# A change to a kernel

A Trainium2 kernel in Tile. Each change is traced through the code before it is run; then its result is given, and at the end why.

## The inputs

From the reference program:

~~~python
D_MODEL = 2048
BATCH = 1
SEQ = 256
DEPTH = 1
HEAD_DIM = 64
N_HEADS_SWA = 16
N_KV_SWA = 2
N_HEADS_FOX = 16
WINDOW = 128
BLOCK = 128
D_FF = 5632
CONV_WIDTH = 3
EPS = 1e-6
D_SWA = N_HEADS_SWA * HEAD_DIM
D_KV_SWA = N_KV_SWA * HEAD_DIM
D_FOX = N_HEADS_FOX * HEAD_DIM
D_MIX = D_SWA + D_FOX
D_IN = D_SWA + 2 * D_KV_SWA + 3 * D_FOX + N_HEADS_FOX
kernel_name = "hymba_swa_sink_fox_alibi_convffn"
_drawn_inputs = setup_inputs
def setup_inputs(seed: int = 0) -> dict:
    key = jax.random.key(seed)
    ks = jax.random.split(key, 17)
    f32 = jnp.float32
    nrm = lambda k, shape, s: jax.random.normal(k, shape, f32) * s
    gain = lambda k, n: 1.0 + 0.05 * jax.random.normal(k, (DEPTH, n), f32)
    return {
        "x": jax.random.normal(ks[0], (BATCH, SEQ, D_MODEL), f32),
        "pre_mix_g": gain(ks[1], D_MODEL),
        "w_in": nrm(ks[2], (DEPTH, D_MODEL, D_IN), D_MODEL ** -0.5),
        "b_forget": 2.0 + 0.5 * jax.random.normal(ks[3], (DEPTH, N_HEADS_FOX), f32),
        "sinks": nrm(ks[4], (DEPTH, N_HEADS_SWA), 1.0),
        "grp_swa_g": gain(ks[5], D_SWA),
        "grp_fox_g": gain(ks[6], D_FOX),
        "w_out": nrm(ks[7], (DEPTH, D_MIX, D_MODEL), D_MIX ** -0.5),
        "post_mix_g": gain(ks[8], D_MODEL),
        "pre_ffn_g": gain(ks[9], D_MODEL),
        "w_up": nrm(ks[10], (DEPTH, D_MODEL, 2 * D_FF), D_MODEL ** -0.5),
        "conv_w": nrm(ks[11], (DEPTH, CONV_WIDTH, 2 * D_FF), CONV_WIDTH ** -0.5),
        "conv_b": nrm(ks[12], (DEPTH, 2 * D_FF), 0.02),
        "w_down": nrm(ks[13], (DEPTH, D_FF, D_MODEL), D_FF ** -0.5),
        "post_ffn_g": gain(ks[14], D_MODEL),
    }
def setup_inputs(seed=0):
    import zlib
    import numpy as np
    out = dict(_drawn_inputs(seed))
    spreads = {}
    factors = {'conv_b': 3.541}
    for name, (base, spread) in spreads.items():
        noise = np.random.default_rng([zlib.crc32(name.encode()), seed]).standard_normal(out[name].shape)
        drawn = base * np.exp(spread * noise) if base else spread * noise
        out[name] = __import__('jax').numpy.asarray(drawn.astype(out[name].dtype))
    for name, factor in factors.items():
        out[name] = (out[name] * factor).astype(out[name].dtype)
    return out
~~~

## The kernel

This version passes the check below. Parts that the changes do not touch are left out, as marked.

~~~python
from contextlib import ExitStack
import concourse.bass as bass
import concourse.tile as tile
from concourse import mybir
from concourse._compat import with_exitstack
from concourse.masks import make_identity
F32 = mybir.dt.float32
F32R = mybir.dt.float32r
BF16 = mybir.dt.bfloat16
AF = mybir.ActivationFunctionType
ALU = mybir.AluOpType
AX = mybir.AxisListType
PSUM = bass.MemoryType.PSUM
DRAM = bass.MemoryType.DRAM
P = 128
S = 256
D = 2048
DFF = 5632
H = 16
KT = D // P
EPS = 1e-6
NEG = -1e30
FHALF = 22
HOLD = 6
SEVENS = (((0, 0, 1, 1, 2, 2), (0,) * 11), ((0, 0, 1, 1, 2), (0, 1, 2)))
STORED = ((0, 2, 10), (0, 0, 1), (0, 0, 3), (0, 0, 5), (1, 0, 1), (1, 0, 3), (1, 2, 0), (1, 2, 1), (1, 2, 2))
SUMS = (0, 768, 1536, 2304, None, 3328)
LOW = (14, 4, 4, 4)
ROOM = 112
@with_exitstack
def hybrid_layer(ctx: ExitStack, tc: tile.TileContext, x, pre_mix_g, w_in, b_forget, sinks,
# ... lines 32 to 35 left out
    xf, of = x[0], out[0]
    w_in, w_out, w_up, w_down = w_in[0], w_out[0], w_up[0], w_down[0]
    conv_w = conv_w[0]
    const = ctx.enter_context(tc.tile_pool(name="const", bufs=1))
    main = ctx.enter_context(tc.tile_pool(name="main", bufs=1))
    wp = ctx.enter_context(tc.tile_pool(name="wp", bufs=4))
    small = ctx.enter_context(tc.tile_pool(name="small", bufs=4))
    ps = ctx.enter_context(tc.tile_pool(name="ps", bufs=1, space=PSUM))
    small.tile([P, ROOM], F32, tag="room", bufs=1, name="room")
    ctx.enter_context(tc.manual_schedule(engines={mybir.EngineType.PE}))
    def bank(tag="acc"):
        return ps.tile([P, 512], F32, tag=tag, bufs=4, name="bank_" + tag)
    now, todo = [0], {}
    def tick():
        now[0] += 1
        for f in todo.pop(now[0], []):
            f()
    def later(n, f):
        todo.setdefault(now[0] + n, []).append(f)
    UNIT = 1024
    WB = 5
    loaded_last = [None]
    def w_load(src, a, c, pin=False, raw=None, after=False):
        if raw is None:
            raw = wp.tile([P, UNIT], F32, tag="raw", bufs=5, name="raw")
        i = sp.dma_start(raw[:, :a * c].rearrange("p (a c) -> p a c", a=a), src)
        before, loaded_last[0] = loaded_last[0], i
        if after:
            behind(i, before)
        if pin:
            tc.keep_in_program_order(i)
        return raw, a, c
    unit, period = [0], [2]
    def w_parts(n, keep=None, held=True):
        if keep and keep[0] is None:
            return keep[1]
        if keep:
            hi, lo = [keep[0].tile([P, UNIT], F32R, tag="h" + x, bufs=keep[1], name="w" + x)
                      for x in ("hi", "lo")]
            return hi[:, :n], lo[:, :n]
        pair = wp.tile([P, 2 * UNIT + 128], F32R, tag="pair", bufs=WB, name="wpair")
# ... lines 77 to 79 left out
        hi, lo = held or (0, 0)
        return pair[:, hi:hi + n], pair[:, UNIT + lo:UNIT + lo + n]
    def w_high(unit, keep=None, held=True):
        raw, a, c = unit
        n = a * c
        hi, lo = w_parts(n, keep, held)
        act.copy(hi, raw[:, :n])
        def low():
            dve.tensor_tensor(lo, raw[:, :n], hi.bitcast(F32), op=ALU.subtract)
        return [x.rearrange("p (a c) -> p a c", a=a) for x in (hi, lo)], low
    def w_split(unit, pin=False, keep=None, begun=None, between=None,
                held=True):
        raw, a, c = unit
        n = a * c
        hi, lo = begun or w_parts(n, keep, held)
# ... lines 95 to 106 left out
    def w_unit(src, a, c, keep=None):
        return w_split(w_load(src, a, c), keep=keep, held=False)
    def w_rows(w, k0, a, c0, c):
        return w[k0 * P:(k0 + a) * P, c0:c0 + c].rearrange("(a p) c -> p a c", p=P)
    ident = const.tile([P, P], F32, tag="ident", name="ident")
    make_identity(nc, ident)
    ones = const.tile([P, P], F32, tag="ones", name="ones")
    pool.memset(ones, 1.0)
    mhalf = const.tile([P, 16], F32, tag="mhalf", name="mhalf")[:, 0:1]
    pool.memset(mhalf, -0.5)
    gpre = const.tile([16, P], F32, tag="gpre", name="gpre")
    act.dma_start(gpre, pre_mix_g.rearrange("o (a p) -> (o a) p", p=P))
    const.tile([P, 112], F32, tag="room", name="room")
    x_in = main.tile([P, 2, D], F32, tag="x", name="x_in")
    xv = xf.rearrange("(t p) c -> p t c", p=P)
    first = [[], []]
    head = wp.tile([P, UNIT], F32, tag="raw", bufs=5, name="raw")
    for i in range(2):
        cs = slice(i * 256, (i + 1) * 256)
# ... lines 126 to 131 left out
    def first_load(c):
        cs = slice(c * 512, (c + 1) * 512)
        tc.keep_in_program_order(sp.dma_start(x_in[:, :, cs], xv[:, :, cs]))
        for i, c0 in enumerate((1024, 0)):
            first[i].append(w_load(w_rows(w_in, c * 4, 4, c0, 256), 4, 256, True))
    first_load(1)
    junk = main.tile([P, 512], BF16, tag="junk", bufs=1, name="junk")
    dve.memset(junk, 0.0)
    warm = bank()
    def warm_up(n):
        for i in range(n):
            pe.matmul(warm, junk[:, 0:P], junk, start=True, stop=True)
    warm_up(6)
    gcol = const.tile([P, 48], F32, tag="gcol", name="gcol")
# ... lines 146 to 148 left out
    def rstd_of(ssq, n, out_tag):
        v = small.tile([P, 1], F32, tag="rv", name="rv")
        dve.tensor_scalar(v, ssq, 1.0 / n, EPS, op0=ALU.mult, op1=ALU.add)
        r = small.tile([P, 1], F32, tag=out_tag, bufs=2, name=out_tag)
        pool.tensor_tensor(r, v, mhalf, op=ALU.pow)
        return r
    hT = main.tile([P, KT, 512], F32R, tag="hT", name="hT")
    def to_T(srcs, t0, n, g0, pin=False):
        for part in range(2):
            for kt, tb in srcs:
                hi = hT[:, kt, t0:t0 + n]
                gk = gcol[:, g0 + kt:g0 + kt + 1]
                if part == 0:
                    i = act.activation(hi, tb, AF.Copy, scale=gk)
                else:
                    i = dve.scalar_tensor_tensor(hT[:, kt, 256 + t0:256 + t0 + n], tb, gk,
                                                 hi.bitcast(F32), op0=ALU.mult, op1=ALU.subtract)
                if pin:
                    tc.keep_in_program_order(i)
    def diag_of(r):
        dg = small.tile([P, P], F32, tag="diag", bufs=2, name="diag")
        dve.tensor_scalar(dg, ident, r, None, op0=ALU.mult)
        return dg
    def row_of(dgs, bk):
        for t, dg in enumerate(dgs):
            pe.matmul(bk[:, t * P:(t + 1) * P], ones, dg, start=True, stop=True)
        return bk[:, 0:256]
    def unit_T(parts, u, banks, ticks=True, halves=False):
        hi, lo = parts
        def high(a):
            kt = u * 4 + a
            for m, b in enumerate(banks):
                pe.matmul(b, hi[:, a, m * P:(m + 1) * P], hT[:, kt, 0:512], start=(kt == 0),
                          stop=(kt == KT - 1))
        def low(a):
            for m, b in enumerate(banks):
                pe.matmul(b[:, 256:512], lo[:, a, m * P:(m + 1) * P],
                          hT[:, u * 4 + a, 0:256], start=False, stop=False)
# ... lines 187 to 202 left out
        def get(u):
            if u not in parts:
                parts[u] = w_split(w_load(w_rows(w, u * 4, 4, c0, 256), 4, 256))
            return parts[u]
        def high(u):
            hi = get(u)[0]
            for a in range(4):
                kt = u * 4 + a
                for m, b in enumerate(banks):
                    pe.matmul(b, hi[:, a, m * P:(m + 1) * P], hT[:, kt, 0:512], start=(kt == 0),
                              stop=(last == (0, kt)))
        def low(u):
            lo = get(u)[1]
            for a in range(4):
                for m, b in enumerate(banks):
                    pe.matmul(b[:, 256:512], lo[:, a, m * P:(m + 1) * P],
                              hT[:, u * 4 + a, 0:256], start=False,
                              stop=(last == (1, u * 4 + a)))
# ... lines 221 to 224 left out
    LONG = ((0, 1), (0, 1, 2, 3), (2, 3))
# ... lines 226 to 228 left out
        def get(u):
            if u not in parts:
                parts[u] = w_split(w_load(w_rows(w, u * 4, 4, c0, 256), 4, 256),
                                   held=(16, 80 if parts or runs[0] else 120))
            return parts[u]
# ... lines 234 to 247 left out
    LATE = ((), (0,), (0, 1), (1, 2, 3), (2, 3))
    def both(x, n):
        return x.unsqueeze(1).to_broadcast([P, 2, n])
    def mm3(b, lhs, t, hi, lo, cols, first, last):
        h, l = lhs[:, t * P:(t + 1) * P], lhs[:, 256 + t * P:256 + (t + 1) * P]
        for i, (a, r) in enumerate(((h, hi), (h, lo), (l, hi))):
            pe.matmul(b, a, r[:, cols], start=(first and i == 0), stop=(last and i == 2))
    def behind(made, first):
        tc.add_manual_dep(
            made.ins, first.ins.name,
            mybir.DependencyInfo(mybir.DependencyClass.NoSync, mybir.DependencyReason.DATA),
            reason="order")
    def split(hi, lo, src):
        high = act.copy(hi, src)
        dve.tensor_tensor(lo, src, hi.bitcast(F32), op=ALU.subtract)
        return high
    with tc.tile_pool(name="mixp", bufs=1) as mp:
        oT = [mp.tile([P, 512], F32R, tag="oT", bufs=16, name=f"oT{j}") for j in range(16)]
        sqs = mp.tile([P, 2, S], F32, tag="sqs", name="sqs")
        att = tc.tile_pool(name="att", bufs=1)
        ap = att.__enter__()
        rpre, dpre = [], []
        sqx = [small.tile([P, 4], F32, tag=f"sqx{t}", bufs=1, name=f"sqx{t}") for t in range(2)]
        def x_part(c, k2s, tag="att"):
            srcs = []
            for k2 in k2s:
                for j in range(2):
                    if tag == "acc" or j == 0:
                        tb = bank(tag)
                    kt = c * 4 + k2 * 2 + j
                    for t in range(2):
                        pe.transpose(tb[:, j * 256 + t * P:j * 256 + (t + 1) * P],
                                     x_in[:, t, kt * P:(kt + 1) * P], ident)
                    srcs.append((kt, tb[:, j * 256:(j + 1) * 256]))
            to_T(srcs, 0, 256, 0, True)
        squares = [(c, t) for c in range(4) for t in range(2)]
        def x_square(n):
            for _ in range(n):
                c, t = squares.pop(0)
                tc.keep_in_program_order(
                    act.activation(junk, x_in[:, t, c * 512:(c + 1) * 512], AF.Square,
                                   accum_out=sqx[t][:, c:c + 1]))
        scr = main.tile([P, 2 * D], F32, tag="y", name="scr")
        rowk, rowq, dist, u0, u1 = (scr[:, i * 256:(i + 1) * 256] for i in range(5))
        rot = [0]
        def scratch():
            rot[0] += 1
            i = 6 + rot[0] % 10
            return scr[:, i * 256:(i + 1) * 256]
        def rows_pre():
            rb = row_of(dpre, bank("att"))
            dve.tensor_copy(rowk, rb)
            act.activation(rowq, rb, AF.Copy, scale=0.125)
        begun = w_parts(UNIT)
        tc.keep_in_program_order(dve.tensor_copy(begun[0][:, 0:512], head[:, 0:512]))
# ... lines 303 to 306 left out
        for u in range(4):
            if u:
                parts = w_split(first[0][u], True)
            else:
                parts = w_split(first[0][u], True, begun=begun,
                                between=lambda: x_part(0, (1,), "acc"))
            if u < 2:
                first_load(u + 2)
            unit_T(parts, u, bkv, False, u == 0)
            if u:
                x_square((2, 3, 2)[u - 1])
            parts = w_split(first[1][u], True)
            if u == 0:
                x_square(1)
            if u < 3:
                x_part(u + 1, (0, 1))
            else:
                for t in range(2):
                    st = small.tile([P, 1], F32, tag="st", name="st")
# ... lines 326 to 330 left out
        gst = const.tile([32, P], F32, tag="gpre", name="gst")
# ... lines 332 to 334 left out
        bfb = const.tile([P, H], F32, tag="bfb", name="bfb")
        sp.dma_start(bfb, b_forget[0].partition_broadcast(P))
        snk = const.tile([P, H], F32, tag="snk", name="snk")
        sp.dma_start(snk, sinks[0].partition_broadcast(P))
        nsnk = const.tile([P, H], F32, tag="nsnk", name="nsnk")
        pool.tensor_scalar(nsnk, snk, -1.0, None, op0=ALU.mult)
        def gains():
            gb2 = bank("att")
            pe.transpose(gb2[:, :32], gst, ident[:32, :32])
            dve.tensor_copy(gcol[:, 16:48], gb2[:, :32])
        later(9, gains)
        pool.iota(dist, pattern=[[-1, 256]], base=P, channel_multiplier=1,
                  allow_small_or_imprecise_dtypes=True)
        pool.affine_select(out=dist, in_=dist, compare_op=ALU.is_ge, fill=-NEG, base=P,
                           pattern=[[-1, 256]], channel_multiplier=1)
        pool.affine_select(out=dist, in_=dist, compare_op=ALU.is_ge, fill=-NEG, base=-1,
                           pattern=[[1, 256]], channel_multiplier=-1)
        for u, base in ((u0, 0), (u1, -P)):
            pool.memset(u, 1.0)
            pool.affine_select(out=u, in_=u, compare_op=ALU.is_ge, fill=0.0, base=base,
                               pattern=[[1, 256]], channel_multiplier=-1)
        vpa = ap.tile([P, 2, 2, P], F32R, tag="vpa", name="vpa")
        vpb = main.tile([P, 2, 2, 8, P], F32R, tag="x", name="vpb")
        NK = 3
        keys = ap.tile([P, 2 * NK, S], F32R, tag="keys", name="keys")
        khi, klo = ([keys[:, i + n, :] for i in range(NK)] for n in (0, NK))
        halves = slice(0, 64), slice(64, 128)
        c_dram = tc.dram_tile([H, S], F32, name="c_dram")
        def evac_sum(b, dst, row):
            c = scratch()
            act.copy(c, b[:, 256:512])
            dve.tensor_tensor(dst, b[:, 0:256], c, op=ALU.add)
            pool.tensor_tensor(dst, dst, row, op=ALU.mult)
        def q_pair(b):
            q = scratch()
            evac_sum(b, q, rowq)
            qh = ap.tile([P, 256], F32R, tag="qh", bufs=6, name="qh")
            ql = ap.tile([P, 256], F32R, tag="ql", bufs=6, name="ql")
            split(qh, ql, q)
            return qh, ql
        def k_pair(b, i):
            k = scratch()
            evac_sum(b, k, rowk)
            split(khi[i], klo[i], k)
        tiles = (1, slice(0, 256)), (0, slice(256, 384))
        def attend(j, q, ki, values, table, h0, sink, at):
            qh, ql = q
            kh, kl = khi[ki], klo[ki]
            st = {}
            def scores():
                p = st["p"]
                sb = [bank("att") for _ in range(2)]
                passes = ((qh, kh), (ql, kh), (qh, kl))
                for cs, t, nk in ((slice(0, 256), 1, 256), (slice(256, 384), 0, P)):
                    for n, (a, b) in enumerate(passes):
                        for e, r in enumerate(halves):
                            pe.matmul(sb[e][:, cs], a[r, t * P:(t + 1) * P], b[r, 0:nk],
                                      start=(n == 0), stop=(n == 2))
                nm = small.tile([P, 2, 2], F32, tag="nm", name="nm")
                for t, cs in tiles:
                    for e in range(2):
                        dve.tensor_tensor_reduce(
                            p[:, e, cs], sb[e][:, cs], p[:, e, cs], -1.0,
                            nsnk[:, h0 + e:h0 + e + 1] if sink else -NEG,
                            ALU.add, ALU.min, nm[:, t, e:e + 1])
                rs = small.tile([P, 2, 2], F32, tag="rs", name="rs")
                if sink:
                    es = small.tile([P, 2, 2], F32, tag="es", name="es")
# ... lines 403 to 405 left out
                for t, cs in tiles:
                    for e in range(2):
                        act.activation(p[:, e, cs], p[:, e, cs], AF.Exp, bias=nm[:, t, e:e + 1],
                                       scale=-1.0, accum_out=rs[:, t, e:e + 1])
                if sink:
                    dve.tensor_tensor(rs, rs, es, op=ALU.add)
                dve.reciprocal(rs, rs)
                for t, cs in tiles:
                    for e in range(2):
                        dve.tensor_scalar(p[:, e, cs], p[:, e, cs], rs[:, t, e:e + 1], None,
                                          op0=ALU.mult)
            def transposes():
                p = st["p"]
                st["h"] = ap.tile([P, 2, 384], F32R, tag="ph", name="ph")
                st["l"] = ap.tile([P, 2, 384], F32R, tag="pl", name="pl")
                for e in range(2):
                    pb = bank("att")
                    for i, c in enumerate((256, 0, P)):
                        pe.transpose(pb[:, i * P:(i + 1) * P], p[:, e, c:c + P], ident)
                    split(st["h"][:, e, :], st["l"][:, e, :], pb[:, :384])
            def pv():
                ph, pl = st["h"], st["l"]
                o = bank("att")
                ov = o.rearrange("p (e q) -> p e q", e=2)
                passes = ((0, ph), (0, pl)) if sink else ((0, ph), (1, ph), (0, pl))
                for n, (hl, p) in enumerate(passes):
                    pe.matmul(ov, values(hl, 0), p[:, :, 0:256], start=(n == 0), stop=False)
                for n, (hl, p) in enumerate(passes):
                    pe.matmul(ov[:, :, P:256], values(hl, 1), p[:, :, 256:384], start=False,
                              stop=(n == len(passes) - 1))
                sq = ap.tile([P, 256], F32, tag="sqo", bufs=1, name="sqo")
                if sink:
                    half = ap.tile([64, 512], F32, tag="half", bufs=1, name="half")
                    act.copy(half, o[64:128, :])
                    ob = scratch()
                    for e in range(2):
                        cs = slice(e * 256, (e + 1) * 256)
                        dve.tensor_tensor(ob[e * 64:(e + 1) * 64, :], o[0:64, cs], half[:, cs],
                                          op=ALU.add)
                    g = gcol[:, 32 + j:33 + j]
                    hi, lo = oT[j][:, 0:256], oT[j][:, 256:512]
                    act.activation(hi, ob, AF.Copy, scale=g)
                    act.activation(sq, ob, AF.Square)
                    dve.scalar_tensor_tensor(lo, ob, g, hi.bitcast(F32), op0=ALU.mult,
                                             op1=ALU.subtract)
                for e in () if sink else range(2):
                    r = slice(e * 64, (e + 1) * 64)
                    g = gcol[r, 32 + j:33 + j]
                    hi, lo = oT[j][r, 0:256], oT[j][r, 256:512]
                    act.activation(hi, ov[r, e, :], AF.Copy, scale=g)
                    act.activation(sq[r, :], ov[r, e, :], AF.Square)
                    dve.scalar_tensor_tensor(lo, ov[r, e, :], g, hi.bitcast(F32), op0=ALU.mult,
                                             op1=ALU.subtract)
                acc = sqs[:, j // 8, :]
                if j % 8 == 0:
                    pool.tensor_copy(acc, sq)
                else:
                    pool.tensor_tensor(acc, acc, sq, op=ALU.add)
            def tables():
                st["p"] = ap.tile([P, 2, 384], F32, tag="p", bufs=2, name="p")
                table(st["p"])
            for n, f in zip((max(at[0] - 3, 1),) + at, (tables, scores, transposes, pv)):
                later(n, f)
        def swa_pair(p, q, at):
            def table(t):
                for e in range(2):
                    slope = 2.0 ** (-8.0 * (2 * p + e + 1) / H)
                    pool.tensor_scalar(t[:, e, 0:256], dist, -slope, None, op0=ALU.mult)
                    pool.tensor_scalar(t[:, e, 256:384], dist[:, P:256], -slope, None,
                                       op0=ALU.mult)
            attend(p, q, p // 4, lambda hl, t: vpa[:, t, p // 4, :], table, 2 * p, True, at)
        cq = ap.tile([P, 2, H], F32, tag="cq", name="cq")
        def fox_pair(p, q, ki, at):
            def table(t):
                cb = ap.tile([P, 2, 256], F32, tag="cb", bufs=2, name="cb")
                sp.dma_start(cb.rearrange("p e k -> p (e k)"),
                             c_dram[2 * p:2 * p + 2, :].rearrange("e k -> (e k)")
                             .partition_broadcast(P))
                for e in range(2):
                    h = 2 * p + e
                    pool.tensor_scalar(t[:, e, 0:256], cb[:, e, :], -1.0, cq[:, 1, h:h + 1],
                                       op0=ALU.mult, op1=ALU.add)
                    pool.tensor_scalar(t[:, e, 256:384], cb[:, e, 0:P], -1.0, cq[:, 0, h:h + 1],
                                       op0=ALU.mult, op1=ALU.add)
                v = t[:, :, P:384]
                pool.affine_select(out=v, in_=v, compare_op=ALU.is_ge, fill=NEG, base=0,
                                   pattern=[[0, 4], [-1, P]], channel_multiplier=1)
            attend(8 + p, q, ki, lambda hl, t: vpb[:, hl, t, p, :], table, 2 * p, False, at)
        def stages(n, m):
            return n, n + 4 + 4 * m, n + 8 + 4 * m
        def kv_a():
            k32 = scratch()
            evac_sum(bkv[0], k32, rowk)
            ksw = scratch()
            sp.dma_start(ksw[64:128, :], k32[0:64, :])
            sp.dma_start(ksw[0:64, :], k32[64:128, :])
            for i, (e_src, o_src) in enumerate(((k32, ksw), (ksw, k32))):
                for r, src in zip(halves, (e_src, o_src)):
                    split(khi[i][r, :], klo[i][r, :], src[r, :])
            v32 = scratch()
            evac_sum(bkv[1], v32, rowk)
            def v_T():
                vb = bank("att")
                for t in range(2):
                    pe.transpose(vb[:, t * P:(t + 1) * P], v32[:, t * P:(t + 1) * P], ident)
                vv = vb[:, :256].rearrange("p (t k d) -> p t k d", t=2, k=2)
                split(vpa[:, :, :, 0:64], vpa[:, :, :, 64:128], vv)
            later(3, v_T)
        kv_a()
# ... lines 515 to 522 left out
        z = ap.tile([P, 2, H], F32, tag="z", name="z")
        for p0, npair, cols in ((0, 3, 384), (3, 3, 384), (6, 2, 272)):
            b2 = [bank(), bank()]
            c0 = 3328 + p0 * P
            per = 3 if cols == 272 else 2
            for k0 in range(0, KT, per):
                na = min(per, KT - k0)
                hi, lo = w_unit(w_rows(w_in, k0, na, c0, cols), na, cols)
                for a in range(na):
                    kt = k0 + a
                    for t, b in enumerate(b2):
                        mm3(b[:, :cols], hT[:, kt, 0:512], t, hi[:, a, :], lo[:, a, :],
                            slice(0, cols), kt == 0, kt == KT - 1)
                    if kt % 4 != 0:
                        tick()
            for t, b in enumerate(b2):
                bv = b[:, :npair * P].rearrange("p (j c) -> p j c", c=P)
                vh, vl = vpb[:, 0, t, p0:p0 + npair, :], vpb[:, 1, t, p0:p0 + npair, :]
                act.activation(vh, bv, AF.Copy, scale=rpre[t])
                dve.scalar_tensor_tensor(vl, bv, rpre[t], vh.bitcast(F32), op0=ALU.mult,
                                         op1=ALU.subtract)
                if cols == 272:
                    dve.scalar_tensor_tensor(z[:, t, :], b[:, 256:272], rpre[t], bfb,
                                             op0=ALU.mult, op1=ALU.add)
        az = ap.tile([P, 2, H], F32, tag="az", name="az")
        act.activation(az, z, AF.Abs)
        act.activation(az, az, AF.Exp, scale=-1.0)
        act.activation(az, az, AF.Ln, bias=1.0)
        lf = ap.tile([P, 2, H], F32, tag="lf", name="lf")
        dve.scalar_tensor_tensor(lf, z, 0.0, az, op0=ALU.min, op1=ALU.subtract)
        def cumsum():
            cb0 = bank("att")
            pe.matmul(cb0[:H, 0:256], lf[:, 0, :], u0, start=True, stop=False)
            pe.matmul(cb0[:H, 0:256], lf[:, 1, :], u1, start=False, stop=True)
            cT = scr[0:H, 1280:1536]
            dve.tensor_copy(cT, cb0[:H, 0:256])
            sp.dma_start(c_dram, cT)
            cb1 = bank("att")
            pe.matmul(cb1[:, 0:H], u0[:, 0:P], lf[:, 0, :], start=True, stop=True)
            pe.matmul(cb1[:, H:2 * H], u0[:, P:256], lf[:, 0, :], start=True, stop=False)
            pe.matmul(cb1[:, H:2 * H], u1[:, P:256], lf[:, 1, :], start=False, stop=True)
            dve.tensor_copy(cq, cb1[:, 0:2 * H].rearrange("p (t h) -> p t h", t=2))
        later(7, cumsum)
        def group_rstd(i, into):
            gbk = bank("att")
            for t in range(2):
                pe.matmul(gbk[:, t:t + 1], sqs[:, i, t * P:(t + 1) * P], ones[:, 0:1],
                          start=True, stop=True)
            for t in range(2):
                into.append(rstd_of(gbk[:, t:t + 1], 1024, f"rg{i}{t}"))
        rstd_a, rstd_b = [], []
        later(18, lambda: group_rstd(0, rstd_a))
        for g in range(4):
            bq = [bank(), bank()]
# ... lines 577 to 580 left out
            for m in range(2):
                ki = (2 * g + m + 2) % NK
                k_pair(bk[m], ki)
                fox_pair(2 * g + m, qs[m], ki, stages(5, m))
        later(stages(5, 1)[2] + 5, lambda: group_rstd(1, rstd_b))
        mix_sb = main.tile([P, 2, D], F32, tag="y", name="mix_sb")
        mix = [[mix_sb[:, t, n * 512:(n + 1) * 512] for n in range(4)] for t in range(2)]
        def out_half(half, evac, chunks):
            for n in chunks:
                b2 = [bank(), bank()]
                for u in range(4):
                    hi, lo = w_unit(w_rows(w_out, half * 8 + u * 2, 2, n * 512, 512), 2, 512)
                    for a in range(2):
                        k = u * 2 + a
                        for t in range(2):
                            mm3(b2[t], oT[half * 8 + k], t, hi[:, a, :], lo[:, a, :],
                                slice(0, 512), k == 0, k == 7)
                        tick()
                for t, b in enumerate(b2):
                    evac(t, n, b)
        def evac_a(t, n, b):
            act.activation(mix[t][n], b, AF.Copy, scale=rstd_a[t])
        out_half(0, evac_a, range(4))
        att.__exit__(None, None, None)
        hold = tc.tile_pool(name="hold", bufs=1)
        hp = hold.__enter__()
        gbc = hp.tile([P, D], F32, tag="gbc", name="gbc_mix")
        sp.dma_start(gbc, post_mix_g[0].partition_broadcast(P))
        x_sb = main.tile([P, 2, D], F32, tag="x", name="x_sb")
        for t in range(2):
            sp.dma_start(x_sb[:, t, :], xf[t * P:(t + 1) * P, :])
        msq = [small.tile([P, 5], F32, tag=f"msq{t}", bufs=1, name=f"msq{t}") for t in range(2)]
        def evac_b(t, n, b, h=None):
            i, cs = (n, slice(0, 512)) if h is None else (4 if h else n,
                                                          slice(h * 256, h * 256 + 256))
            m = mix[t][n][:, cs]
            dve.scalar_tensor_tensor(m, b[:, cs], rstd_b[t], m, op0=ALU.mult, op1=ALU.add)
            act.activation(junk[:, cs], m, AF.Square, accum_out=msq[t][:, i:i + 1])
            pool.tensor_tensor(m, m, gbc[:, n * 512:(n + 1) * 512][:, cs], op=ALU.mult)
        out_half(1, evac_b, range(2))
        hT2 = main.tile([P, KT, 512], F32R, tag="hT", name="hT2")
        hT = hT2
        dffn, rmix = [], []
        sq2 = [small.tile([P, 4], F32, tag=f"sqm{t}", bufs=1, name=f"sqm{t}") for t in range(2)]
        def mix_rstd(t):
            st = small.tile([P, 1], F32, tag="st", name="st_m")
            dve.tensor_reduce(st, msq[t][:, 0:4 + t], axis=AX.X, op=ALU.add)
            rmix.append(rstd_of(st, D, f"rmix{t}"))
        def residual(t, n):
            xs = x_sb[:, t, n * 512:(n + 1) * 512]
            dve.scalar_tensor_tensor(xs, mix[t][n], rmix[t], xs, op0=ALU.mult, op1=ALU.add)
        def turn(t, n):
            tb = bank("att")
            for j in range(4):
                c = n * 512 + j * P
                pe.transpose(tb[:, j * P:(j + 1) * P], x_sb[:, t, c:c + P], ident)
            kts = [(n * 4 + j, tb[:, j * P:(j + 1) * P]) for j in range(4)]
            def high():
                for kt, b in kts:
                    act.activation(hT[:, kt, t * P:(t + 1) * P], b, AF.Copy,
                                   scale=gcol[:, 16 + kt:17 + kt])
            def low(some=slice(0, 4)):
                for kt, b in kts[some]:
                    dve.scalar_tensor_tensor(hT[:, kt, 256 + t * P:256 + (t + 1) * P], b,
                                             gcol[:, 16 + kt:17 + kt],
                                             hT[:, kt, t * P:(t + 1) * P].bitcast(F32),
                                             op0=ALU.mult, op1=ALU.subtract)
            return high, low
        def x_squares(t):
            for n in range(4):
                act.activation(junk, x_sb[:, t, n * 512:(n + 1) * 512], AF.Square,
                               accum_out=sq2[t][:, n:n + 1])
        def out_cols(n, t, cs):
            b = bank()
            for k, hi, lo in kept[n]:
                mm3(b[:, cs], oT[8 + k], t, hi, lo, cs, k == 0, k == 7)
            return b
# ... lines 658 to 675 left out
        def gate_unit(u):
            (hi, lo), low = w_high(w_load(w_rows(w_up, u * 4, 4, 0, 256), 4, 256))
            gate.extend((hi[:, i, :], lo[:, i, :]) for i in range(4))
            return low
# ... lines 680 to 707 left out
    with tc.tile_pool(name="ffn", bufs=1) as fp:
        cst = fp.tile([P, 512], F32, tag="s", name="cst")[0:88, :].rearrange("p (k c) -> p k c", k=4)
# ... lines 710 to 712 left out
        cw = fp.tile([P, 4, 88], F32, tag="cw", name="cw")
        rowf = fp.tile([P, 256], F32, tag="rowf", name="rowf")
        def ffn_tables():
            for t in range(2):
                st2 = small.tile([P, 1], F32, tag="st", name="st_x")
                dve.tensor_reduce(st2, sq2[t], axis=AX.X, op=ALU.add)
                dffn.append(diag_of(rstd_of(st2, D, f"rffn{t}")))
            def rows():
                cbk = bank("att")
                for k in range(4):
                    pe.transpose(cbk[:, k * 88:(k + 1) * 88], cst[:, k, :], ident[:88, :88])
                dve.tensor_copy(cw.rearrange("p k c -> p (k c)"), cbk[:, :352])
                dve.tensor_copy(rowf, row_of(dffn, bank("att")))
            return rows
        NU = 2
        ubuf = [fp.tile([P, 2, 258], F32, tag=f"u{i}", name=f"u{i}") for i in range(NU)]
        for u in ubuf:
            pool.memset(u[:, :, 0:2], 0.0)
        fp.tile([P, 16], F32, tag="gap", name="gap")
        cnt = [0]
        x_dram = tc.dram_tile([2 * P, D], F32, name="x_dram")
        def rows_of(b):
            u = ubuf[cnt[0] % NU]
            cnt[0] += 1
            if type(b) is list:
                for m, x in enumerate(b):
                    c = fp.tile([P, 256], F32, tag="cs", bufs=1, name="cs")
# ... lines 740 to 746 left out
        def conv(u, ch, y):
            act.activation(y, u[:, 2:258], AF.Identity, bias=cw[:, 3, ch:ch + 1],
                           scale=cw[:, 2, ch:ch + 1])
            dve.scalar_tensor_tensor(y, u[:, 1:257], cw[:, 1, ch:ch + 1], y, op0=ALU.mult,
                                     op1=ALU.add)
            dve.scalar_tensor_tensor(y, u[:, 0:256], cw[:, 0, ch:ch + 1], y, op0=ALU.mult,
                                     op1=ALU.add)
            return y
# ... lines 755 to 762 left out
                def load(j=j, b=b):
                    b.append(room())
                    for a in range(2):
                        tc.keep_in_program_order(
                            sp.dma_start(b[0][:, 2 * a:2 * a + 2, :], src[:, a, :, j]))
                def add(b=b):
                    x = b[0]
                    for y, p, q in ((x[:, 0:2], x[:, 0:2], x[:, 1:4:2]),
                                    (x[:, 3], x[:, 3], x[:, 0]), (x[:, 2], x[:, 2], x[:, 3])):
                        tc.keep_in_program_order(dve.tensor_tensor(y, p, q, op=ALU.add))
                def store(j=j, b=b):
                    tc.keep_in_program_order(sp.dma_start(t[:, :, j], b[0]))
# ... lines 775 to 779 left out
            def v(x, t):
                return x.rearrange("p (h t c) -> p h t c", h=2, t=2)[:, :, t, :]
            def each(kts):
                for kt in kts:
                    for m, b in enumerate(banks):
                        yield kt, b, slice(m * P, (m + 1) * P)
            def gate_high(t, *kts):
                for kt, b, ms in each(range(*kts)):
                    pe.matmul(v(b, t), gate[kt][0][:, ms], v(hT[:, kt, 0:512], t),
                              start=(t == 0 and kt == 0), stop=False)
            def gate_low(u):
                for kt, b, ms in each(range(u * 4, u * 4 + 4)):
                    pe.matmul(b[:, 256:512], gate[kt][1][:, ms], hT[:, kt, 0:256],
                              start=False, stop=(kt == KT - 1))
# ... lines 794 to 809 left out
        ysq = [small.tile([P, 5], F32, tag=f"ysq{t}", bufs=1, name=f"ysq{t}") for t in range(2)]
        gbf = None
        def g_tile(j):
            return fp.tile([P, 512], F32R, tag="G", bufs=FHALF, name=f"G{j}")[:, 0:512]
        G = [[g_tile(j) for j in range(FHALF)], []]
# ... lines 815 to 817 left out
        def sums_at(half, u):
            at, w = SUMS[min(u, 5)], 384 if u < least[half] or u > 5 else 512
            if not sums:
                sums.extend([main.tile([P, 4096], F32R, tag="x", name="sums"),
                             fp.tile([P, UNIT], F32R, tag="gb1", name="more")])
            if u == FHALF // 2 - 1:
                x, w = sums[2], 512
            else:
                x = sums[1][:, 0:2 * w] if at is None else sums[0][:, at:at + 2 * w]
            return w, x[:, :w], x[:, w:]
        def parts_of(half, k, t):
            return G[half][k][:, t * P:(t + 1) * P], G[half][k][:, 256 + t * P:256 + (t + 1) * P]
        def sums_of(half, u):
            w, hi, lo = sums_at(half, u)
            x = [(hi[:, i:i + P], lo[:, i:i + P]) for i in range(0, w, P)]
            return x if w == 512 else x + [parts_of(half, u * 2, 1)]
        kept_sums = {}
        def late_sums(u):
            v = kept_sums[u]
            if u == FHALF // 2 - 1:
                sums.append(fp.tile([P, UNIT], F32R, tag="gb2", name="late"))
                pool.dma_start(sums[2], v)
                return
            w, hi, lo = sums_at(0, u)
            x = sums[0][:, SUMS[5]:SUMS[5] + 2 * w].rearrange("p (h c) -> p h c", h=2)
            z = G[0][u * 2].rearrange("p (h t c) -> p h t c", h=2, t=2)[:, :, 1, :]
            v = v.rearrange("p (h c) -> p h c", h=2)
            pool.dma_start(x, v[:, :, 0:w])
            pool.dma_start(z, v[:, :, w:512])
        gains, downs, LAST = [], [], FHALF // 2 - HOLD
        def down(half, t, n, b, gain=None):
            ys = y_sb[:, t, n * 512:(n + 1) * 512]
            downs.append(dve.tensor_tensor(ys, b, ys, op=ALU.add))
            if half:
                act.activation(junk, ys, AF.Square, scale=D ** -0.5,
                               accum_out=ysq[t][:, n:n + 1])
                (gain or pool.tensor_tensor)(
                    ys, ys, gbf[n // 2][:, n % 2 * 512:(n % 2 + 1) * 512], op=ALU.mult)
        def products(b, held, hi, lo, opened, closes=False):
            for i, (x, r) in enumerate(((held[0], hi), (held[0], lo), (held[1], hi))):
                pe.matmul(b, x, r, start=b not in opened and not i,
                          stop=closes and i == 2)
            opened.append(b)
        latest = [None]
        def split_into(dst, src, n):
            hi, lo = (x[:, :n * 512] for x in dst)
            latest[0] = split(hi, lo, src[:, :n * 512])
            return [(hi[:, i:i + 512], lo[:, i:i + 512]) for i in range(0, n * 512, 512)]
        def add(top, low, first=None):
            b11, b12, b21, b22 = (x[:, i:i + 512] for x in (top, low) for i in (0, 512))
            for y, p, q in ((b11, b11, b12), (b12, b12, b22), (b22, b22, b11), (b21, b21, b22)):
                made = dve.tensor_tensor(y, p, q, op=ALU.add)
                if first and y is b11:
                    behind(made, first)
        def room_of(early, tag, bufs, name):
            if early:
                return early.pop(0)
            return tag and fp.tile([P, UNIT], F32, tag=tag, bufs=bufs, name=name)
# ... lines 876 to 909 left out
        def four(half, n, u, pair, opened):
            hi, lo = w_unit(w_rows(w_down, half * FHALF + u * 2, 2, n * 512, 512), 2, 512)
            for i in range(2):
                for t in range(2):
                    products(pair[t], parts_of(half, u * 2 + i, t), hi[:, i, :], lo[:, i, :], opened,
                             u == FHALF // 2 - 1 and i == 1)
        def fold(half, n, a, c, d, f):
# ... lines 917 to 924 left out
            else:
                s = fp.tile([P, 512], F32, tag="s", name="s")
# ... lines 927 to 935 left out
        def gated(us, c0, yy):
            gates = []
            for m, u in enumerate(us):
                gates.append(conv(u, c0 // P + m, yy[:, m, :]))
            return gates
        def gelu(gates):
            for y in gates:
                act.activation(y, y, AF.Gelu_apprx_tanh)
        def valued(us, c0, yy, gates):
            ys = [conv(u, 44 + c0 // P + m, yy[:, 2 + m, :]) for m, u in enumerate(us)]
            for y, x in zip(ys, gates):
                dve.tensor_tensor(y, y, x, op=ALU.mult)
            return ys
        def sums_of_y(half, g, ys):
            s = fp.tile([P, 512], F32, tag="s", name="s")
            (a11, a21), (a12, a22) = [(y[:, 0:P], y[:, P:256]) for y in ys]
            s2, s3, s4, s1 = (s[:, i * P:i * P + P] for i in range(4))
            if g < least[half]:
                s1 = a21
            pool.tensor_tensor(s3, a11, a21, op=ALU.subtract)
            pool.tensor_tensor(s1, a21, a22, op=ALU.subtract)
            pool.tensor_tensor(s2, s1, a11, op=ALU.subtract)
            pool.tensor_tensor(s4, a12, s2, op=ALU.add)
            return s
        def split_G(half, g, m, y):
            gt = G[half][g * 2 + m]
            split(gt[:, 0:256], gt[:, 256:512], y)
        def split_sums(half, g, s):
            w, *parts = sums_at(half, g)
            split(*parts, s[:, :w])
        def keep_sums(g, s):
            x = fp.tile([P, UNIT], F32R, tag="gb2", name="late")
            high = split(x[:, 0:512], x[:, 512:1024], s)
            if latest[0]:
                behind(high, latest[0])
            kept_sums[g] = tc.dram_tile([P, UNIT], F32R, name="s_dram")
            pool.dma_start(kept_sums[g], x)
        def joined():
# ... lines 974 to 991 left out
            def load():
                if wanted:
                    loaded.append(w_load(*wanted.pop(0)))
            def unit(held=False):
                x = w_split(loaded.pop(0), held=held)
                load()
                return x
            def held_unit(u):
                return unit((16, 80 if u else 120))
            def rows(u):
                return [w_load(w_rows(w_down, u * 2 + i, 1, 1024, 1024), 1, 1024,
                               raw=fp.tile([P, UNIT], F32, tag=f"gb{2 - 2 * i}", name=x),
                               after=not u and not i)[0]
                        for i, x in enumerate(("top", "low"))]
            def begin(u, w11, w21, w22):
                products(a, parts_of(0, u * 2, 0), *w11, opened, u == final)
                products(b, parts_of(0, u * 2 + 1, 0), *w21, opened, u == final)
                products(e, sums_of(0, u)[2], *w22, opened, u == final)
            def end(u, t1, t3, t4, t2):
                s2, s3, s4, s1 = sums_of(0, u)
                products(d, s1, *t1, opened, u == final)
                products(f, s3, *t3, opened, u == final)
                products(c, s2, *t2, opened, u == final)
                products(g7, parts_of(0, u * 2 + 1, 1), *t4, opened, u == final)
            def two(x, n):
                hi, lo = (v.rearrange("p a c -> p (a c)") for v in x)
                return [(hi[:, i:i + 512], lo[:, i:i + 512]) for i in range(0, n * 512, 512)]
# ... lines 1019 to 1025 left out
            for g in range(steps + 1):
# ... lines 1027 to 1067 left out
                yy = fp.tile([P, 4, 256], F32, tag="yy", bufs=2, name="yy")
# ... lines 1069 to 1091 left out
        for half in range(2):
# ... lines 1093 to 1096 left out
            for g in range(0 if half else FHALF // 2):
# ... lines 1098 to 1107 left out
                yy = fp.tile([P, 4, 256], F32, tag="yy", bufs=2, name="yy")
# ... lines 1109 to 1124 left out
                if not g:
                    four_of = main.tile([P, 4, 4, 256], F32, tag="y", name="staged")
# ... lines 1127 to 1131 left out
            if half == 1:
                rest = main.tile([P, KT, 512], F32R, tag="hT", name="rest")
# ... lines 1134 to 1136 left out
            if not half:
                four_of = main.tile([P, 4, UNIT], F32, tag="y", name="early")
                early = [four_of[:, i] for i in range(4)]
            for n in (0, 2) if half else (0,):
# ... lines 1141 to 1146 left out
                for i in range(FHALF // 2 - len(at)):
# ... lines 1148 to 1158 left out
                    if not half and i == 0:
                        early.clear()
                        y_sb = main.tile([P, 2, D], F32, tag="y", name="y_sb")
# ... lines 1162 to 1165 left out
                    if i == max((0, *at)):
                        if gains:
                            past = small.tile([P, 1], F32, tag="ry", bufs=2, name="past")
# ... lines 1169 to 1179 left out
                if half and not tail:
                    gbf = [fp.tile([P, UNIT], F32, tag=f"gb{i}", name=f"gbc_ffn{i}")
# ... lines 1182 to 1191 left out
        def before_last(t, n):
            st = small.tile([P, 1], F32, tag="st", name="st_y")
            dve.tensor_reduce(st, ysq[t][:, 0:n], axis=AX.X, op=ALU.add)
            v = small.tile([P, 1], F32, tag="rv", name="rv")
            dve.tensor_scalar(v, st, EPS, None, op0=ALU.add)
            return v
        def rstd_y(t, n, v):
            v2 = small.tile([P, 1], F32, tag="rv", name="rv")
            dve.tensor_tensor(v2, ysq[t][:, n:n + 1], v, op=ALU.add)
            r = small.tile([P, 1], F32, tag="ry", bufs=2, name="ry")
            pool.tensor_tensor(r, v2, mhalf, op=ALU.pow)
            return r
        def square(t, i, b, cs):
            act.activation(junk[:, cs], b[:, cs], AF.Square, scale=D ** -0.5,
                           accum_out=ysq[t][:, i:i + 1])
        def gained(ys, b, cs):
            dve.tensor_tensor(ys, b[:, cs], gbf[1][:, 512:][:, cs], op=ALU.mult)
        def finish(t, cs, r, q, y=None):
            dve.scalar_tensor_tensor(y_sb[:, t, cs], y_sb[:, t, cs] if y is None else y, r,
                                     x_sb[:, t, cs], op0=ALU.mult, op1=ALU.add)
            q.dma_start(of[t * P:(t + 1) * P, cs], y_sb[:, t, cs])
        held = []
# ... lines 1214 to 1227 left out
        x_sb = main.tile([P, 2, D], F32, tag="x", name="x_end")
# ... lines 1229 to 1240 left out
        last = fp.tile([P, 256], F32, tag="cs", bufs=1, name="last")
# ... lines 1242 to 1259 left out
_INS = ['x', 'pre_mix_g', 'w_in', 'b_forget', 'sinks', 'grp_swa_g', 'grp_fox_g', 'w_out',
        'post_mix_g', 'pre_ffn_g', 'w_up', 'conv_w', 'conv_b', 'w_down', 'post_ffn_g']
_OUTS = [((1, 256, 2048), 'float32')]
def kernel(**inputs):
# ... lines 1264 to 1270 left out
    for name in _INS:
        a = _np.ascontiguousarray(inputs[name])
        arrays[f"in_{name}_dram"] = a
        args.append(nc.dram_tensor(f"in_{name}_dram", a.shape, _mybir.dt.from_np(a.dtype), kind="ExternalInput").ap())
    for i, (shape, dtype) in enumerate(_OUTS):
        dt = _mybir.dt.from_np(_np.dtype(dtype))
        args.append(nc.dram_tensor(f"out_{i}_dram", shape, dt, kind="ExternalOutput").ap())
# ... lines 1278 to 1283 left out
~~~

## The check

Each version is built for the chip and then run in the instruction-level simulator with its race detector on. The run must end, and the outputs must be finite and agree with the reference within bounds. A version can fail by a data race, a semaphore race, a deadlock, NaN or inf, wrong values, a read of memory that it has not written, or a refusal by the build. The simulator fills memory that was never written with NaN and refuses most reads of bytes that still belong to an earlier tile. Tile gives a tile its slot at its first write; tiles of one tag take their slots in the order in which the code first writes them, while other ready work may be reordered; a deadlock over slots is found when the kernel is built. The race detector takes semaphore waits and drains, with what follows from them, as order. Queue order serves between TensorE's matmuls and transposes, except in the row-tile case below; on another engine it does not order a compute instruction's write after an earlier compute instruction's read, whatever the distance. It also counts as data races, when nothing orders them, two engines on one PSUM bank and 32-partition quadrant, reads included; two matmuls from different row tiles of one tiling mode into one bank and quadrant; and two Pool instructions in which different Q7 cores both read or both write the same 16 partitions, the cores being counted from each operand's start partition. A wait on an engine's compute instruction covers its earlier compute instructions. Most reads of SBUF or PSUM bytes last written under another tensor's name are refused, padding included.

## Change 1, to the kernel above

~~~diff
--- before.py
+++ after.py
@@ -354,7 +354,7 @@
             pool.affine_select(out=u, in_=u, compare_op=ALU.is_ge, fill=0.0, base=base,
                                pattern=[[1, 256]], channel_multiplier=-1)
         vpa = ap.tile([P, 2, 2, P], F32R, tag="vpa", name="vpa")
-        vpb = main.tile([P, 2, 2, 8, P], F32R, tag="x", name="vpb")
+        vpb = main.tile([P, 2, H, P], F32R, tag="x", name="vpb")
         NK = 3
         keys = ap.tile([P, 2 * NK, S], F32R, tag="keys", name="keys")
         khi, klo = ([keys[:, i + n, :] for i in range(NK)] for n in (0, NK))
@@ -427,35 +427,24 @@
                 ph, pl = st["h"], st["l"]
                 o = bank("att")
                 ov = o.rearrange("p (e q) -> p e q", e=2)
-                passes = ((0, ph), (0, pl)) if sink else ((0, ph), (1, ph), (0, pl))
-                for n, (hl, p) in enumerate(passes):
-                    pe.matmul(ov, values(hl, 0), p[:, :, 0:256], start=(n == 0), stop=False)
-                for n, (hl, p) in enumerate(passes):
-                    pe.matmul(ov[:, :, P:256], values(hl, 1), p[:, :, 256:384], start=False,
-                              stop=(n == len(passes) - 1))
+                for e, to in ((slice(0, 2), ov),) if sink else ((0, ov[:, 0]), (1, ov[:, 1])):
+                    for n, (t, x) in enumerate(((0, ph), (0, pl), (1, ph), (1, pl))):
+                        pe.matmul(to[..., P * t:256], values(e, t),
+                                  x[:, e, 256 * t:256 + P * t], start=(n == 0), stop=(n == 3))
                 sq = ap.tile([P, 256], F32, tag="sqo", bufs=1, name="sqo")
-                if sink:
-                    half = ap.tile([64, 512], F32, tag="half", bufs=1, name="half")
-                    act.copy(half, o[64:128, :])
-                    ob = scratch()
-                    for e in range(2):
-                        cs = slice(e * 256, (e + 1) * 256)
-                        dve.tensor_tensor(ob[e * 64:(e + 1) * 64, :], o[0:64, cs], half[:, cs],
-                                          op=ALU.add)
-                    g = gcol[:, 32 + j:33 + j]
-                    hi, lo = oT[j][:, 0:256], oT[j][:, 256:512]
-                    act.activation(hi, ob, AF.Copy, scale=g)
-                    act.activation(sq, ob, AF.Square)
-                    dve.scalar_tensor_tensor(lo, ob, g, hi.bitcast(F32), op0=ALU.mult,
-                                             op1=ALU.subtract)
-                for e in () if sink else range(2):
-                    r = slice(e * 64, (e + 1) * 64)
-                    g = gcol[r, 32 + j:33 + j]
-                    hi, lo = oT[j][r, 0:256], oT[j][r, 256:512]
-                    act.activation(hi, ov[r, e, :], AF.Copy, scale=g)
-                    act.activation(sq[r, :], ov[r, e, :], AF.Square)
-                    dve.scalar_tensor_tensor(lo, ov[r, e, :], g, hi.bitcast(F32), op0=ALU.mult,
-                                             op1=ALU.subtract)
+                half = ap.tile([64, 512], F32, tag="half", bufs=1, name="half")
+                act.copy(half, o[64:128, :])
+                ob = scratch() if sink else ap.tile([P, 256], F32, tag="ob", bufs=1, name="ob")
+                for e in range(2):
+                    cs = slice(e * 256, (e + 1) * 256)
+                    dve.tensor_tensor(ob[e * 64:(e + 1) * 64, :], o[0:64, cs], half[:, cs],
+                                      op=ALU.add)
+                g = gcol[:, 32 + j:33 + j]
+                hi, lo = oT[j][:, 0:256], oT[j][:, 256:512]
+                act.activation(hi, ob, AF.Copy, scale=g)
+                act.activation(sq, ob, AF.Square)
+                dve.scalar_tensor_tensor(lo, ob, g, hi.bitcast(F32), op0=ALU.mult,
+                                         op1=ALU.subtract)
                 acc = sqs[:, j // 8, :]
                 if j % 8 == 0:
                     pool.tensor_copy(acc, sq)
@@ -473,7 +462,7 @@
                     pool.tensor_scalar(t[:, e, 0:256], dist, -slope, None, op0=ALU.mult)
                     pool.tensor_scalar(t[:, e, 256:384], dist[:, P:256], -slope, None,
                                        op0=ALU.mult)
-            attend(p, q, p // 4, lambda hl, t: vpa[:, t, p // 4, :], table, 2 * p, True, at)
+            attend(p, q, p // 4, lambda e, t: vpa[:, t, p // 4, :], table, 2 * p, True, at)
         cq = ap.tile([P, 2, H], F32, tag="cq", name="cq")
         def fox_pair(p, q, ki, at):
             def table(t):
@@ -490,7 +479,7 @@
                 v = t[:, :, P:384]
                 pool.affine_select(out=v, in_=v, compare_op=ALU.is_ge, fill=NEG, base=0,
                                    pattern=[[0, 4], [-1, P]], channel_multiplier=1)
-            attend(8 + p, q, ki, lambda hl, t: vpb[:, hl, t, p, :], table, 2 * p, False, at)
+            attend(8 + p, q, ki, lambda e, t: vpb[:, t, 2 * p + e, :], table, 2 * p, False, at)
         def stages(n, m):
             return n, n + 4 + 4 * m, n + 8 + 4 * m
         def kv_a():
@@ -536,8 +525,9 @@
                     if kt % 4 != 0:
                         tick()
             for t, b in enumerate(b2):
-                bv = b[:, :npair * P].rearrange("p (j c) -> p j c", c=P)
-                vh, vl = vpb[:, 0, t, p0:p0 + npair, :], vpb[:, 1, t, p0:p0 + npair, :]
+                bv = b[:, :npair * P].rearrange("p (h c) -> p h c", c=64)
+                heads = slice(2 * p0, 2 * (p0 + npair))
+                vh, vl = vpb[:, t, heads, 0:64], vpb[:, t, heads, 64:128]
                 act.activation(vh, bv, AF.Copy, scale=rpre[t])
                 dve.scalar_tensor_tensor(vl, bv, rpre[t], vh.bitcast(F32), op0=ALU.mult,
                                          op1=ALU.subtract)
~~~

### Trace

1. The hunks, in order:
- `vpb` becomes `[P, 2, H, P]` under `main` tag `x`.
- `pv` gets a new matmul loop into one `att` bank.
- The evacuation through `half` and `ob` now serves both branches. FoX takes a new `ap` tag `ob`, bufs 1.
- The `swa_pair` lambda only renames its argument.
- The `fox_pair` lambda reads `vpb[:, t, 2 * p + e, :]`.
- The V evacuation writes `vh` and `vl` as 64-column halves per head.

2. Shape of `vpb`. The old product per partition is 2·2·8·128 = 4096 words, and the new one is 2·16·128 = 4096. `x_in` is 2·2048 = 4096. The tag keeps its size, so neither the slot nor the wait on the readers of `x_in` changes.

3. Does the V write cover what is read?
- For `p0=0, npair=3`, `bv` is `[P, 6, 64]`, `heads` is 0:6, and `vh` is `[P, 6, 64]` with step 128.
- For p0=3, heads are 6:12 from 384 columns.
- For p0=6, npair=2, heads are 12:16 from columns 0:256, and 256:272 still feed `z`.
- Both `t` are written, so 2·16·128 words are covered.
- Head 2p+e comes from bank columns (2(p−p0)+e)·64, the old pair column p plus e·64.
- The last FoX pair, p=7, reads heads 14 and 15, which exist.
- `vl` reads `vh` of the same head, so DVE follows ACT through a tracked dependency. The interleaved halves share no bytes.

4. Loop parse. `for e, to in ((slice(0, 2), ov),) if sink else (...)` iterates over one of the two tuples.
- Sink, n=0: `to[..., 0:256]` is `[128,2,256]`, and `x[:, 0:2, 0:256]` matches.
- Sink, n=2: t=1 gives `to[..., 128:256]` and `x[:, 0:2, 256:384]`, both 2·128 columns.
- Order, start and stop are those of the old sink branch: (0,ph),(0,pl),(1,ph),(1,pl).
- FoX, e=0: `ov[:, 0]` is columns 0:256 and `x[:, 0, 0:256]` matches. With t=1 it is 128 columns on each side.
- FoX, e=1 uses bank columns 256:512 and reaches 384:512 with t=1.

Every output stays within 512 fp32 words. K=M=128 in F32R on both operands is legal, and 128 moving F32R columns already occur in `scores`. The printed lines do not show how the access pattern handles `...`. NumPy-like indexing is the documented style, so nothing shown refuses it.

5. Does the second FoX `start=True` damage head 0? The Trainium skill's PSUM page says `first_mm` clears written-bits over the whole 2 KiB bank and keeps the data. Head 0 has had all four matmuls by then, and none returns to columns 0:256. Within head 1, n=0 sets bits on 256:512, n=1 adds there, and n=2 and n=3 add on 384:512. The groups are sequential rather than open together, so both sums survive. All these matmuls use the full row range, so there are no different row tiles.

6. Arithmetic. `transposes` places source columns 256, 0, 128 at 0, 128, 256. `ph[:, e, 0:256]` therefore holds key tile 0 for query tiles 0 and 1, and 256:384 holds key tile 1 for query tile 1. The matmul column choices agree. The stationary operand is [hi 64 | lo 64], so partitions 0–63 receive hi·(ph+pl) and partitions 64–127 receive lo·(ph+pl). `o[0:64, cs] + half[:, cs]` is the full value for head e, written at partitions e·64. The old FoX code omitted lo·pl; the new one includes it, a tiny improvement.

7. Operand legality in the evacuation. `half` copies PSUM partitions 64:128 to SBUF 0:64 on ACT. The DVE add has one PSUM and one SBUF input and writes at partition 0 or 64. ACT then reads SBUF `ob` with `g` as a [P,1] scale. `gcol[:, 32 + j]` ends at j=15, column 47 of 48, written by `gains`. Both halves of `ob` are written before ACT reads all 128 partitions, so no unwritten byte is read.

8. Which waits vanished? FoX formerly released the bank after ACT and DVE reads. It now releases it after the ACT copy and two DVE adds. DVE needs `half`, which ACT made from the same bank, so the engines are ordered through that data. The adds read `o` after the copy finished, so no two engines read the bank at once. `oT[j]` is written by ACT, then DVE; `sq` by ACT, then read by Pool. All are ordinary tracked accesses.

9. Why is `ob` separate, and can slots lock? Late FoX pairs run under ticks inside `out_half(0, ...)`, when `mix_sb` has taken tag `y`. A `scratch()` there would touch a released tile; the FoX branch takes `ob` from `ap` instead, so `rot` is unchanged. Slots `half`, `ob` and `sqo` each have one buffer. Their readers (the adds; ACT and DVE; Pool's sum) precede the next pair's first write in program order and need no later matmul. The fixed PE order adds no backward edge. `ap` is already used by `sq` in this same stage, so its lifetime until `att.__exit__` is no new demand.

10. Space, in bytes per partition, small tiles padded to 32.
- `const`: 512+512+64+512+448+192+64·3 = 2432.
- `small`: about 3072, with its room, diag and statistics.
- `main`: 16384+32768+16384+1024 = 66560.
- `wp`: 20480+43520 = 64000.
- `mixp`: 34816.
- `att` before: 2048+6144+6144+6144+3072+3072+6144+1024+2048+4096+4·128 = 40448; with `ob`, 41472.

The sum is 212352. The Trainium skill's SBUF page gives 224−16 KiB, about 208 KiB. This leaves about 500 bytes. As a cross-check, the printed `fp` tiles come to 45056+8192+2048+4160+1408+1024+1024+12288+64 = 75264, the same as the old `mixp` plus `att`. Unseen tiles in omitted lines could eat the margin, though none is shown. By the printed tiles it fits, narrowly.

11. Stale names: `ob` is the last new tag opened in `att`, after `cb`, `z`, `az` and `lf`, so earlier addresses need not move. `hold` takes 8 KiB for `gbc` after `att` closes, with tracked releases.

12. Weighing. No order, shape or value fault was found. The riskiest new access is FoX head 1 restarting a bank that holds head 0's finished sum. It is closed by `stop=(n == 3)` and by the head-major loop, since no later head-0 matmul exists. The residual risks are the margin of about 500 bytes and the unseen handling of `...`. The forecast is that the version passes.

Verdict before the run: it passes the check (chance of passing: 84 in 100).

### Result

The version passed the check. It also gave the right result on a Trainium2 chip.

## Why change 1 passed

A near version deadlocked:

~~~text
DeadlockException: Deadlock detected!
Tile x_sb_3410 (needed by I-3411, InstDMACopy from kernel.py::601) is waiting for a slot of tag 'x' of pool 'main' (bufs=1); all of that tag's slots are held by vpb_434.
Tile mix_sb_2944 (needed by I-3111, InstActivation from kernel.py::592) is waiting for a slot of tag 'y' of pool 'main' (bufs=1); all of that tag's slots are held by scr_137.
Tile bank_acc_3231 (needed by I-3238, InstMatmult from kernel.py::254) is waiting for a slot of tag 'acc' of pool 'ps' (bufs=4); all of that tag's slots are held by bank_acc_2945, bank_acc_2946, bank_acc_3113, bank_acc_3114.
[cut]
~~~

From that version to this one:

~~~diff
--- before.py
+++ after.py
@@ -435,5 +435,5 @@
                 half = ap.tile([64, 512], F32, tag="half", bufs=1, name="half")
                 act.copy(half, o[64:128, :])
-                ob = scratch()
+                ob = scratch() if sink else ap.tile([P, 256], F32, tag="ob", bufs=1, name="ob")
                 for e in range(2):
                     cs = slice(e * 256, (e + 1) * 256)
~~~

The place most easily broken is the destination of the two adds in `pv` for FoX: `ob = scratch() if sink else ap.tile([P, 256], F32, tag="ob", bufs=1, name="ob")`. The last group's FoX pairs have `pv` due at ticks 13 and 17 (`stages(5, 0)`, `stages(5, 1)`). `out_half(0, evac_a, range(4))` gives 8 ticks per chunk, so both run after the first chunk's `evac_a`, which makes the first write to `mix_sb` and needs the only slot of tag `y`.

In the near version `ob` came from `scratch()`, a slice of `scr`. `scr` then keeps tag `y` until those late `pv` uses are done. PE keeps its written order, so the tick-17 matmuls come after the third chunk's first ones. Those need an `acc` bank, and all four are held by two chunks awaiting `evac_a`, which awaits `mix_sb`.

The message names this ring: `mix_sb_2944` waits for `scr_137`, and `bank_acc_3231` waits for four held banks. `x_sb_3410` waiting on `vpb_434` is likely a consequence, since the late pairs still read `vpb`.

With the `ap` tile, `scr` has no reader that late. SWA keeps `scratch()`. The rule, a slot taken at first write and held until the last access, comes from the check and the message.

The trace in hindsight. The forecast was right. Step 9 decided it, by separating `ob` from `scratch()` for the late FoX pairs. One clause there is false: "A scratch() there would touch a released tile". The message shows `scr_137` still holding its slot, with `mix_sb_2944` waiting, so the build deadlocks. Step 9 also never ran the ticks: 13 and 17 against 8 per chunk.

Step 12 called the head 1 restart the riskiest access; the near version's run points to `ob`. Step 10 recounts to 212352 bytes, leaving about 500, with tiles in left-out lines not counted. The pass settles that space doubt and the handling of `...` from step 4.

To carry over. When a deferred stage gains a write into a shared scratch tile, count the ticks to its last run against the first write of the next tile under the same one-slot tag. If the new tile's first write frees banks that PE work ordered before that last run needs, the build deadlocks.
